# Two hybrid decoder layers with RWKV, SSD and latent-attention branches

A Trainium2 kernel in Tile, and a series of changes to it. Each change is traced through the code, then its result is given.

The kernel runs two layers (`L = 2`) over 1024 tokens in two halves of `HT` = 512, with dense projections feeding an RWKV branch, an SSD branch and an MLA branch. `Plan` records every engine call, links calls by the tile regions that they read and write, and `issue` emits them in the order that it has planned; the framework adds the semaphores and gives each tile its slot. Many float32 operands are split into a rounded F32R `hi` and a remainder `lo`, and their products are summed in PSUM from hi and lo terms. In `rwkv_a2` the tiles `BK` and `GG` are built on the vector engine, multiplied into `pD` banks and masked back into `GG`. In `mla` the scores are accumulated from five matmuls per bank, where `QQ` holds the rounded rope query in both halves and `K[b]` holds the rope key's hi rows above its lo rows.

## The inputs

The reference program's inputs, by name, type and shape:

~~~text
x: float32 [1, 1024, 1024]
c: float32 [1, 1024]
positions: int32 [1, 1024]
ada_w: float32 [2, 1024, 3072]
ada_b: float32 [2, 3072]
norm_w: float32 [2, 1024]
w_in: float32 [2, 1024, 4680]
q_norm_w: float32 [2, 256]
w_uq: float32 [2, 256, 768]
kv_norm_w: float32 [2, 128]
w_ukv: float32 [2, 128, 1024]
conv_w: float32 [2, 4, 1024]
conv_b: float32 [2, 1024]
dt_bias: float32 [2, 8]
a_log: float32 [2, 8]
d_skip: float32 [2, 8]
ssd_norm_w: float32 [2, 512]
mu_rkv: float32 [2, 3, 512]
mu_w: float32 [2, 64]
mu_a: float32 [2, 64]
w0: float32 [2, 512]
w_lora_b: float32 [2, 64, 512]
a0: float32 [2, 512]
a_lora_b: float32 [2, 64, 512]
k_k: float32 [2, 512]
k_a: float32 [2, 512]
r_k: float32 [2, 8, 64]
lnx_w: float32 [2, 512]
lnx_b: float32 [2, 512]
w_out: float32 [2, 1536, 1024]
final_norm_w: float32 [1024]
~~~

## The kernel

This version passes the check below. Parts that the changes do not touch are left out, as marked.

~~~python
from collections import defaultdict
from contextlib import ExitStack, contextmanager
from heapq import heappop, heappush
import concourse.bass as bass
import concourse.tile as tile
from concourse import bass_utils, mybir
from concourse._compat import with_exitstack
F32 = mybir.dt.float32
F32R = mybir.dt.float32r
I32 = mybir.dt.int32
AF = mybir.ActivationFunctionType
ALU = mybir.AluOpType
AX = mybir.AxisListType
L = 2
P = 128
KT = 8
HT = 512
NEG = -3.0e38
EPS = 1e-6
GN_EPS = 64e-5
DECAY = 0.606531
T_WA = 0
T_R, T_K, T_V, T_G = 1, 5, 9, 13
T_XBC = 17
T_KD = 25
T_Z = 26
T_Q = 30
T_KV = 32
T_GM = 33
N_TILES = 37
PP_NORM, PP_MUR, PP_MUK, PP_MUV, PP_MUWA = 0, 8, 12, 16, 20
PP_W0, PP_A0, PP_KK, PP_KA, PP_RK = 21, 25, 29, 33, 37
PP_LNW, PP_LNB, PP_SNW = 41, 45, 49
PP_CB, PP_CW = 53, 61
PP_QN, PP_KVN, PP_ADAB = 93, 95, 96
PP_DTB, PP_ALOG, PP_DSK, PP_FN = 120, 128, 136, 144
NPP = 152
C_ID, C_MD, C_SM, C_BO, C_IF, C_SG, C_S4, C_M1 = 0, 128, 256, 768, 896, 897, 898, 902
NCST = 1030
N_H2, N_RT, N_RI, N_RQ, N_RL, N_CT, N_WR, N_WL, N_WH, N_B2 = 18, 6, 2, 2, 3, 4, 3, 3, 3, 20
N_BK, N_GG, N_BX, N_AR, N_BM, N_TT, N_RV, N_GT = 1, 2, 3, 1, 1, 2, 2, 2
RW_T = 0
PS_BX = "ra"
FT = "ra"
FV = 6
NQ = 1
HG = 2
SG = ()
FIRST = ("mf", "mf", "sc", "sc", "pv", "tf", "ch")
PS_TI = "ch"
PS_MR = "ch"
SY = 0
PR_S = 0
PR_L = 4000000
LQ = 1
TLB = 1
PS_TL = "ch"
EVA = 1
EVG = 0
SW = (1, 1, 1, 1, 1, 1, 1, 1)
SA = ("ssssssss", "vvvvvvvv")
PR_X, PR_Q = 5000000, 1000000
SX, SV, SB = 0, 0, 0
SG0 = "bbgggggg"
SBP, SBC, SCH = "ra", "ra", 2
SRB = "tf"
PQ = 1
PB = 1
PX = "b2"
WAT = "rv"
LOT = "rl"
PSB = dict(ra=1, ch=1, mf=2, tf=1, sc=2, pv=1)
PR_A, PR_B, PR_E, PR_H, PR_W, PR_F, PR_C, PR_D, PR_I = 1000002, 991115, 3000000, 3000000, 3000000, 200, 0, 3000000, 4000000
ORDER = (T_R, T_WA, T_XBC, T_V, T_K, T_KD, T_XBC + 1, T_XBC + 4, T_G, T_R + 1, T_XBC + 6, T_K + 1, T_V + 1,
         T_XBC + 3, T_XBC + 2, T_XBC + 7, T_Z, T_Z + 1, T_XBC + 5, T_Z + 2, T_Q, T_Q + 1, T_Z + 3, T_KV, T_G + 1,
         T_R + 2, T_K + 2, T_V + 2, T_GM, T_GM + 1, T_G + 2, T_R + 3, T_V + 3, T_GM + 2, T_GM + 3, T_G + 3, T_K + 3)
HALO = set(range(T_WA, T_G)) | set(range(T_XBC, T_XBC + 8))
LATENCY = {"SS": 143, "SD": 147, "SV": 142, "SP": 270, "SG": 170, "VS": 128, "VD": 122, "VV": 127, "VP": 256, "VG": 155,
           "PS": 197, "PV": 196, "PD": 220, "PG": 224, "PP": 3, "GS": 75, "GD": 67, "GV": 60, "GP": 135, "GG": 102,
           "DS": 908, "DV": 907, "DP": 1063, "DG": 935, "DD": 900}
DMA_SP = True
EXTRA = {"S": 70, "V": 93, "G": 50, "Q": 50, "P": 31}
DRAIN = 195
LOCK = {"V": 81, "G": 30}
def _is_ap(x):
    return type(x).__name__ == "AP"
def _size(ap):
    n = 1
    for _, k in ap.ap[1:]:
        n *= k
    return n
def _space(ap):
    return str(ap.space).split(".")[-1]
def _region(ap):
    if _space(ap) == bass.MemoryType.DRAM:
# ... lines 96 to 118 left out
def _meet(r, q):
    if r[0] >= q[1] or q[0] >= r[1]:
        return False
    a, b, i, j = r[2], q[2], 0, 0
    while i < len(a) and j < len(b):
        if a[i][1] <= b[j][0]:
            i += 1
        elif b[j][1] <= a[i][0]:
            j += 1
        else:
            return True
    return False
class Op:
    def __init__(self, i, q, fn, args, kw, rank):
# ... lines 133 to 202 left out
class Engine:
    def __init__(self, plan, eng, q):
        self._plan, self._eng, self._q = plan, eng, q
    def __getattr__(self, name):
        fn = getattr(self._eng, name)
        if name == "dma_start" and DMA_SP:
            return lambda *a, **kw: self._plan.record("Q", self._plan.tc.nc.sync.dma_start, a, kw)
        return lambda *a, **kw: self._plan.record(self._q, fn, a, kw)
class Plan:
    def __init__(self, tc):
        self.tc, self.ops, self.off = tc, [], 0
    def engine(self, eng, q):
        return Engine(self, eng, q)
    @contextmanager
    def ahead(self, offset):
        self.off += offset
        yield
        self.off -= offset
    def record(self, q, fn, args, kw):
        self.ops.append(Op(len(self.ops), q, fn, args, kw, -self.off))
    def link(self):
        seen, tiles = defaultdict(list), {}
        for o in self.ops:
            o.deps, o.next, o.tiles, new = set(), [], [], []
            for w, x in [(True, x) for x in o.writes] + [(False, x) for x in o.reads]:
                t, r = x.tensor, _region(x)
                if getattr(t, "tag", None) is not None:
# ... lines 230 to 276 left out
        def retry(tag, t):
            for o in parked.pop(tag, ()):
                heappush(coming[o.q], (max(t, ready[o.i]), o.rank, o.i))
# ... lines 280 to 351 left out
    def issue(self):
        with self.tc.manual_schedule():
            for i in self.order():
                o = self.ops[i]
                o.fn(*o.args, **o.kw)
@with_exitstack
def hybrid_layers_kernel(ctx: ExitStack, tc: tile.TileContext, A, out):
    nc = tc.nc
    plan = Plan(tc)
    V, S, G, PE, SP = (plan.engine(e, q) for e, q in ((nc.vector, "V"), (nc.scalar, "S"), (nc.gpsimd, "G"),
                                                      (nc.tensor, "P"), (nc.sync, "Q")))
    TQ, AL, AS, BL, BM, BS, EQ = SP, S, S, S, SP, S, SP
    cpool = ctx.enter_context(tc.tile_pool(name="cpool", bufs=1))
    lpool = ctx.enter_context(tc.tile_pool(name="lpool", bufs=1))
    sm = ctx.enter_context(tc.tile_pool(name="sm", bufs=3))
    wp = ctx.enter_context(tc.tile_pool(name="wp", bufs=N_WH))
    hp = ctx.enter_context(tc.tile_pool(name="hp", bufs=N_H2))
    rup = ctx.enter_context(tc.tile_pool(name="rup", bufs=2))
    rkp = ctx.enter_context(tc.tile_pool(name="rkp", bufs=2))
    rtp = ctx.enter_context(tc.tile_pool(name="rtp", bufs=N_RT))
    rip = ctx.enter_context(tc.tile_pool(name="rip", bufs=N_RI))
    ctp = ctx.enter_context(tc.tile_pool(name="ctp", bufs=N_CT))
    rlp = ctx.enter_context(tc.tile_pool(name="rlp", bufs=N_RL))
    rqp = ctx.enter_context(tc.tile_pool(name="rqp", bufs=N_RQ))
    bp = ctx.enter_context(tc.tile_pool(name="bp", bufs=N_B2))
    dr = ctx.enter_context(tc.tile_pool(name="dr", bufs=2, space=bass.MemoryType.DRAM))
    ps = ctx.enter_context(tc.tile_pool(name="ps", bufs=2, space=bass.MemoryType.PSUM))
    ctr = [0]
    def nm(s):
        ctr[0] += 1
        return f"{s}{ctr[0]}"
    def mk(pool, tag, dshape, bufs=None):
        def f(shape=dshape, dt=F32, leaf=""):
            name = nm(leaf or tag)
            if bufs:
                return pool.tile(list(shape), dt, name=name, tag=tag, bufs=bufs)
            return pool.tile(list(shape), dt, name=name, tag=tag)
        return f
# ... lines 390 to 405 left out
    WATS = dict(rt=rt, b2=b2, ct=ct, rl=rl, rv=rv, tt=tt)
    def s1(n, tag=None, bufs=None):
        if bufs:
            return sm.tile([P, n], F32, name=nm("s"), tag=tag or f"s{n}", bufs=bufs)
        return sm.tile([P, n], F32, name=nm("s"), tag=tag or f"s{n}")
    def bank(tag):
        return ps.tile([P, HT], F32, name=nm("ps"), tag=tag, bufs=PSB[tag])
    def mm(o, lhsT, rhs, start=True, stop=True):
        PE.matmul(o, lhsT, rhs, start=start, stop=stop)
    def f32(ap):
        return ap.bitcast(F32)
    def bc(ap, axis, n):
        u = ap.unsqueeze(axis)
        shp = list(u.shape)
        shp[axis] = n
        return u.broadcast_to(shp)
    def hs_(e):
        return slice(64 * e, 64 * e + 64)
    cst = cpool.tile([P, NCST], F32, name="cst")
# ... lines 425 to 432 left out
    nhalf = cpool.tile([P, 8], F32, name="nhalf")
    V.memset(nhalf, -0.5)
    cact = cpool.tile([P, KT], F32, name="cact")
# ... lines 436 to 442 left out
    bones_r = cpool.tile([P, 128], F32R, name="bones_r")
# ... lines 444 to 448 left out
    rope_d = dr.tile([2, 2, P, HT], F32, name="rope_d", bufs=1)
# ... lines 450 to 471 left out
    def split_w(src, n=HT):
        raw = wp.tile([P, HT], F32, name=nm("wr"), tag="wr", bufs=N_WR)
        hi = wp.tile([P, HT], F32R, name=nm("wh"), tag="wh")
        lo = wp.tile([P, HT], F32R, name=nm("wl"), tag="wl", bufs=N_WL)
        srcs = src if isinstance(src, list) else [(raw[:, 0:n], src)]
        with plan.ahead(PR_D):
            for dst, ap in srcs:
                SP.dma_start(dst if not callable(dst) else dst(raw), ap)
        with plan.ahead(PR_W):
            S.activation(hi[:, 0:n], raw[:, 0:n], AF.Copy)
            V.tensor_tensor(lo[:, 0:n], raw[:, 0:n], f32(hi[:, 0:n]), op=ALU.subtract)
        return hi, lo
    def colsum(acc, o, tag):
        pst = bank(tag)
        nj, n = o.shape[1], acc.shape[1] // 128
        for j in range(n):
            PE.transpose(pst[:, 128 * j:128 * j + 128], acc[:, 128 * j:128 * j + 128], ident)
        view = pst[:, 0:128 * n].rearrange("p (c j t) -> p j c t", j=nj, t=128)
        V.tensor_reduce(o, view if n > nj else view[:, :, 0], axis=AX.XY if n > nj else AX.X, op=ALU.add)
    def rms_fin(acc, mean_scale, eps, tag="tf", rtag=None, nj=4):
        r = s1(4, rtag or "rms" + tag, 2)[:, 0:nj]
        colsum(acc, r, tag)
        V.tensor_scalar(r, r, mean_scale, eps, op0=ALU.mult, op1=ALU.add)
        G.tensor_tensor(r, r, nhalf[:, 0:nj], op=ALU.pow)
        return r
    def rows_bcast(r, tag):
        pb = bank(tag)
        for j in range(r.shape[1]):
            PE.transpose(pb[:, 128 * j:128 * j + 128], r[:, j:j + 1].broadcast_to([P, P]), ident)
        return pb
    def layer_params(l):
        pp = lpool.tile([P, NPP], F32, name=nm("pp"), tag="pp", bufs=2)
        with plan.ahead(PR_I if l == 0 else 0):
            SP.dma_start(pp, A["pp"][l])
        dp = lpool.tile([P, 96], F32, name=nm("dp"), tag="dp", bufs=2)
        d = {"_n": 0}
        def put(key, n, fn):
            o = d["_n"]
            ap = dp[:, o:o + n]
            fn(ap)
            d["_n"] = o + n
            d[key] = ap
# ... lines 514 to 520 left out
        def aexp(o):
            S.activation(o, pp[:, PP_ALOG:PP_ALOG + 8], AF.Exp)
            V.tensor_scalar(o, o, -1.0, None, op0=ALU.mult)
        put("a", 8, aexp)
        def skip(o):
            for e in range(2):
                V.tensor_copy(o[hs_(e)], pp[hs_(e), PP_DSK + e:PP_DSK + 8:2])
        put("dsk", 4, skip)
        d["pp"] = pp
        d["halo"] = lpool.tile([P, 3 * T_Z], F32, name=nm("halo"), tag="halo")
        G.memset(d["halo"], 0.0)
        d["md"] = lpool.tile([P, 24], F32, name=nm("md"), tag="md", bufs=2)
        d["B"], d["A"], d["gate"] = d["md"][:, 0:8], d["md"][:, 8:16], d["md"][:, 16:24]
        d["St"] = lpool.tile([P, 4, 64], F32, name=nm("Srk"), tag="Srk")
        d["Sg"] = [lpool.tile([P, 256], F32, name=nm("Sg"), tag=f"Sg{g}") for g in range(2)]
        d["kn"] = [[dr.tile([P, HT], F32, name=nm("kn"), tag=f"kn{b}{h}") for h in range(4)] for b in range(2)]
        d["vv"] = [dr.tile([4, P, HT], F32, name=nm("vv"), tag=f"vv{b}") for b in range(2)]
        d["kpc"] = dr.tile([64, HT], F32, name=nm("kpc"), tag="kpc")
        return d
    def ada(l, d, m, g, alloc, acca):
        def fetch(kt):
            t = alloc()[:, 0:HT]
            with plan.ahead(PR_L):
                (SP, S)[LQ].dma_start(t, A["ada"][l, m, kt, :, HT * g:HT * g + HT])
            return t
# ... lines 546 to 555 left out
    def ada_acc(acc, raw, i, kt):
        if i == 0:
            V.tensor_scalar(acc, raw, cact[:, kt:kt + 1], None, op0=ALU.mult)
        else:
            V.scalar_tensor_tensor(acc, raw, cact[:, kt:kt + 1], acc, op0=ALU.mult, op1=ALU.add)
    def ada_end(d, m, g, acc, tag="mf", n=4):
        o = d["md"][:, 8 * m + n * g:8 * m + n * g + n]
        colsum(acc, o, tag)
        V.tensor_tensor(o, o, d["pp"][:, PP_ADAB + 8 * m + n * g:PP_ADAB + 8 * m + n * g + n], op=ALU.add)
        if m == 1:
            V.scalar_tensor_tensor(o, o, 1.0, d["pp"][:, PP_NORM + n * g:PP_NORM + n * g + n], op0=ALU.add, op1=ALU.mult)
    def aca():
        return lpool.tile([P, HT], F32, name=nm("ac"), tag="ac")
    def stat_ahead(x_d, sl, st):
        def load_x(kt):
            t = ct()
            with plan.ahead(PR_L):
                (SP, S)[LQ].dma_start(t, x_d[:, kt, sl])
            return t
# ... lines 575 to 585 left out
        st.append(rms_fin(acc, 1.0 / 1024, EPS, "mf", rtag="rstat"))
    def rms_rows(xs, mean_scale, alloc, tag, eng):
        acc = alloc()
        S.activation(acc, xs[0], AF.Square)
        for x in xs[1:]:
            sq = alloc()
            S.activation(sq, x, AF.Square)
            eng.tensor_tensor(acc, acc, sq, op=ALU.add)
        return rows_bcast(rms_fin(acc, mean_scale, EPS, tag), tag)
    def make_h(d, xs, r, H, kts):
        for kt in kts:
# ... lines 597 to 600 left out
            if kt % HG == HG - 1:
                V.tensor_scalar(t, t, sb, None, op0=ALU.add)
                V.tensor_tensor(b, t, f32(a), op=ALU.subtract)
            else:
                V.scalar_tensor_tensor(b, t, sb, f32(a), op0=ALU.add, op1=ALU.subtract)
            H[0].append(a)
            H[1].append(b)
    def stat_add(src, f, acc):
        n = src.shape[1]
        t = acc if f == 0 else ct()
        S.activation(t[:, 0:n], src, AF.Square)
        if f > 0:
            (V if f >= FV else G).tensor_tensor(acc[:, 0:n], acc[:, 0:n], t[:, 0:n], op=ALU.add)
    def proj(pst, wh, wl, xh, xl, ks, w0=0, first=True, last=True):
        n = 3 * len(ks)
        i = 0
        for j, kt in enumerate(ks):
            ws = slice(w0 + 128 * j, w0 + 128 * j + 128)
            for w, x in ((wh, xh), (wh, xl), (wl, xh)):
                mm(pst, w[:, ws], x[kt], start=(first and i == 0), stop=(last and i == n - 1))
                i += 1
    def inproj_part(l, ti, H, pst, g):
        wh, wl = split_w(A["w_in"][l, ti, :, HT * g:HT * g + HT])
        proj(pst, wh, wl, H[0], H[1], range(4 * g, 4 * g + 4), first=(g == 0), last=(g == 1))
    def inproj(l, d, ti, H, U):
        pst = bank("mf")
        for g in range(2):
            inproj_part(l, ti, H, pst, g)
        evac(d, ti, pst, U)
    def evac(d, ti, pst, U):
        st = ct((P, HT + 3))
        U[ti] = dr.tile([P, HT + 3], F32, name=nm("U"), tag=f"U{ti}")
# ... lines 633 to 642 left out
    def load(U, ti, alloc):
        t = alloc()
        (AL if alloc is rl else BL).dma_start(t, U[ti][:, 3:HT + 3])
        return t
    def silu2(x, dst, alloc):
        th = alloc()
        S.activation(th, x, AF.Tanh, scale=0.5)
        V.scalar_tensor_tensor(dst, th, 1.0, x, op0=ALU.add, op1=ALU.mult)
    def shifted(src, d, muc, omc, alloc):
        raw, o = ri(), alloc()
        AL.dma_start(raw, src)
        S.activation(o, raw[:, 3:HT + 3], AF.Identity, scale=d["om"][:, omc:omc + 1])
        V.scalar_tensor_tensor(o, raw[:, 2:HT + 2], d["pp"][:, muc:muc + 1], o, op0=ALU.mult, op1=ALU.add)
        return o
    def rwkv_in(d, U):
        wa = shifted(U[T_WA], d, PP_MUWA, 12, WATS[WAT])
        S.activation(wa[0:64], wa[0:64], AF.Tanh)
        WW, AA, lo = (lpool.tile([P, HT], F32R, name=nm("wa"), tag=f"wa{i}") for i in range(3))
        for e, o in ((0, WW), (1, AA)):
            for i in range(2):
                S.activation(o[hs_(i)], wa[hs_(e)], AF.Copy)
            V.tensor_tensor(lo[hs_(e)], wa[hs_(e)], f32(o[hs_(e)]), op=ALU.subtract)
        return WW, AA, lo
    def c8(ap):
        return ap.rearrange("p (c t) -> p c t", c=8)
    def rwkv_a1(d, U, p, wa):
# ... lines 669 to 673 left out
        pw = bank("ra")
        mm(pw, d["lora"][0][:, fs], wa[0], stop=False)
        mm(pw, d["lora"][0][0:64, fs], wa[2][0:64], start=False)
        lw = rt()
        S.activation(lw, pw, AF.Tanh, scale=0.5, bias=d["w0a0h"][:, p:p + 1])
        pa = bank("ra")
        mm(pa, d["lora"][1][:, fs], wa[1], stop=False)
        mm(pa, d["lora"][1][64:128, fs], wa[2][64:128], start=False)
        th = rt()
        S.activation(th, pa, AF.Tanh, scale=0.5, bias=d["w0a0h"][:, 4 + p:5 + p])
# ... lines 684 to 697 left out
        PC = s1(8, "PC", 4)
        for e in range(2):
            V.tensor_copy(PC[hs_(1 - e)], Pt[hs_(e), :, 64])
        pq = bank("ra")
        if PQ:
            hi, lo = WATS[PX](dt=F32R, leaf="leafh"), WATS[PX](dt=F32R, leaf="leafl")
            split(sq, hi, lo)
            mm(pq[0:2, :], bones_r[:, 0:128:64], hi, stop=False)
            mm(pq[0:2, :], bones_r[:, 0:128:64], lo, start=False)
        else:
            mm(pq[0:2, :], bones[:, 0:128:64], sq)
        S.activation(sq[0:2], pq[0:2], AF.Copy)
        qd = dr.tile([4, 8, 32], F32, name=nm("qd"), tag="qd")
        for e in range(2):
            qv = sq[e:e + 1].rearrange("o (c b t) -> o c b t", c=8, b=2)
            for b in range(2):
                AS.dma_start(qd[2 * e + b].unsqueeze(0), qv[:, :, b])
        return dict(r=r, k=k, v=v, th=th, m=m, Pt=Pt, iP=iP, PC=PC, qd=qd)
    def rwkv_a2(d, p, u):
        pp = d["pp"]
        r, k, v, th, m, Pt, iP = (u[x] for x in ("r", "k", "v", "th", "m", "Pt", "iP"))
        BK = bk((P, 8, 2, 64))
        GG = gg((P, 8, 4, 64))
        Ge = [GG[:, :, 2 * e:2 * e + 2] for e in range(2)]
        BB = bx((P, 8, 2, 64))
        for e in range(2):
            hs = hs_(e)
            V.tensor_tensor(BK[hs, :, e, :], c8(th)[hs], c8(iP)[hs], op=ALU.mult)
            V.tensor_tensor(BK[hs, :, 1 - e, :], c8(m)[hs], c8(iP)[hs], op=ALU.mult)
            V.scalar_tensor_tensor(Ge[e][hs, :, 1 - e, :], c8(k)[hs], d["nkk"][hs, p:p + 1], Pt[hs, :, 0:64],
                                   op0=ALU.mult, op1=ALU.mult)
            V.tensor_tensor(Ge[e][hs, :, e, :], c8(r)[hs], Pt[hs, :, 1:65], op=ALU.mult)
        Ar = ar((P, 8, 64))
        for e in range(2):
            hs, ks = hs_(e), hs_(1 - e)
            for g in range(2):
                cs = slice(4 * g, 4 * g + 4)
                pD = bank("ra")
                pDv = pD.rearrange("p (c t) -> p c t", c=4)
                for c in range(4):
                    mm(pDv[:, c], BK[hs, 4 * g + c].rearrange("p a t -> p (a t)"),
                       Ge[e][hs, 4 * g + c].rearrange("p a t -> p (a t)"))
                S.activation(Ar[hs, cs], pDv[hs, :, hs_(1 - e)], AF.Copy)
                V.tensor_tensor(BB[hs, cs, e, :], pDv[hs, :, hs], bc(mD[hs, hs_(1 - e)], 1, 4), op=ALU.mult)
                V.tensor_tensor(Ge[e][ks, cs].rearrange("p c a t -> p c (a t)"), pDv[ks],
                                bc(mD[ks], 1, 4), op=ALU.mult)
        V.scalar_tensor_tensor(r, r, pp[:, PP_RK + p:PP_RK + p + 1], m, op0=ALU.mult, op1=ALU.mult)
        pbn = bank("ra")
        if PB:
            hi, lo = WATS[PX](dt=F32R, leaf="leafh"), WATS[PX](dt=F32R, leaf="leafl")
            split(r, hi, lo)
            mm(pbn, bones_r, hi, stop=False)
            mm(pbn, bones_r, lo, start=False)
        else:
            mm(pbn, bones, r)
        V.tensor_tensor(r, pbn, v, op=ALU.mult)
        u["sp"] = dr.tile([P, HT], F32, name=nm("sp"), tag="sp", bufs=3)
        AS.dma_start(u["sp"], r)
        u.update(BK=BK, GG=GG, G=Ge, Ar=Ar, BB=BB)
    def rwkv_bx(u):
        BK, v, Ge, BB = u["BK"], u["v"], u["G"], u["BB"]
        GT = [gt_((P, 4, 128)) for _ in range(2)]
        for g in range(2):
            pT = bank(PS_BX)
            for c in range(4):
                PE.transpose(pT[:, 128 * c:128 * c + 128], u["GG"][:, 4 * g + c, 1:3].rearrange("p a t -> p (a t)"), ident)
            S.activation(GT[g], pT.rearrange("p (c t) -> p c t", c=4), AF.Copy)
        for g in range(2):
            cs = slice(4 * g, 4 * g + 4)
            pT = bank(PS_BX)
            for c in range(4):
                PE.transpose(pT[:, 128 * c:128 * c + 128], BK[:, 4 * g + c].rearrange("p a t -> p (a t)"), ident)
            pTv = pT.rearrange("p (c t) -> p c t", c=4)
            for e in range(2):
                hs, ks = hs_(e), hs_(1 - e)
                S.activation(BB[hs, cs, 1 - e, :], pTv[hs, :, hs], AF.Copy)
                V.tensor_copy(Ge[e][ks, cs, 1 - e, :], pTv[ks, :, hs])
        for e in range(2):
            G.tensor_copy(Ge[e][hs_(e), :, 1 - e, :], bc(ident[hs_(e), hs_(e)], 1, 8))
        X = bx((P, 8, 128))
        pT = bank(PS_BX)
        for c in range(4):
            PE.transpose(pT[:, 128 * c:128 * c + 128], v[:, 128 * c:128 * c + 128], ident)
        pTv = pT.rearrange("p (c t) -> p c t", c=4)
        for e in range(2):
            for par in range(2):
                src = pTv[hs_(par), :, hs_(e)]
                S.activation(X[hs_(1 - e), par::2, hs_(e)], src, AF.Copy)
        u.update(GT=GT, X=X)
    def rwkv_mr(u):
        T, GT, BB, Ge = u["T"], u["GT"], u["BB"], u["G"]
        for g in range(2):
            pE = bank(PS_MR)
            pEv = pE.rearrange("p (c t) -> p c t", c=4)
            for c in range(4):
                for e in range(2):
                    hs = hs_(e)
                    mm(pEv[hs, c], T[hs, 4 * g + c], GT[g][hs, c])
            ET = GT[g]
            S.activation(ET, pEv, AF.Copy)
            for e in range(2):
                hs = hs_(e)
                pM = bank(PS_MR)
                for c in range(4):
                    mm(pM[:, 128 * c:128 * c + 128], ET[hs, c], BB[hs, 4 * g + c].rearrange("p a t -> p (a t)"))
                o = Ge[e][:, 4 * g:4 * g + 4].rearrange("p c a t -> p c (a t)")
                V.tensor_tensor(o, pM.rearrange("p (c t) -> p c t", c=4), o, op=ALU.add)
    def tinv_a(u):
        Ar, qd = u["Ar"], u["qd"]
        ad = dr.tile([4, 8, 32, 32], F32, name=nm("ad"), tag="ad")
# ... lines 808 to 811 left out
        Q = lpool.tile([P, 32, 32], F32, name=nm("Q"), tag="Q")
# ... lines 813 to 826 left out
        W = rq((P, 32, 8))
        TQ.dma_start(W.rearrange("p t m -> p (t m)"), A["w0"])
        tmp = rqp.tile([P, 2, 76], F32, name=nm("tmp"), tag="tmp", bufs=1)
# ... lines 830 to 834 left out
        TT = rq((P, 8, 32))
        V.tensor_tensor(TT, W.rearrange("p t m -> p m t"), bc(iqs, 2, 32), op=ALU.mult)
        td = dr.tile([32, 8, 4, 32], F32, name=nm("td"), tag="td")
        for s in range(4):
            TQ.dma_start(td[:, :, s], TT[32 * s:32 * s + 32])
        T = tt((P, 8, 64))
# ... lines 841 to 866 left out
    def chain(d, u, hf, p):
        X, Ge, PC = (u[k] for k in ("X", "G", "PC"))
        St = d["St"]
        for e in range(2):
            hs = hs_(e)
            if hf == 0:
                V.memset(X[hs, 0, hs], 0.0)
            else:
                V.tensor_copy(X[hs, 0, hs], St[hs, p])
        Y = bm((P, 8, 64))
        for g in range(2):
            pc = bank("ch")
            pcv = pc.rearrange("p (c t) -> p c t", c=4)
            for c in range(4 * g, 4 * g + 4):
                for e in range(2):
                    mm(pcv[:, c % 4, hs_(e)], Ge[e][:, c].rearrange("p a t -> p (a t)"), X[:, c, hs_(e)])
                if c == 7 and hf == 1:
                    continue
                o = [X[hs_(e), c + 1, hs_(e)] if c < 7 else St[hs_(e), p] for e in range(2)]
                S.activation(o[0], pcv[64:128, c % 4, 0:64], AF.Copy, scale=PC[64:128, c:c + 1])
                V.tensor_scalar(o[1], pcv[0:64, c % 4, 64:128], PC[0:64, c:c + 1], None, op0=ALU.mult)
            for e in range(2):
                hs = hs_(e)
                S.activation(Y[hs, 4 * g:4 * g + 4], pcv[hs, :, hs], AF.Copy)
        return Y
    def tail_a(Y):
# ... lines 893 to 904 left out
    def tail_b(d, p, u, Y, sq, yd, U):
# ... lines 906 to 909 left out
        YT = sq.rearrange("p c t -> p (c t)")
        pTv = pT.rearrange("p (c t) -> p c t", c=4)
        YTv = YT.rearrange("p (c a t) -> p c a t", c=4, a=2)
        for a in range(2):
            for e in range(2):
                S.activation(YTv[hs_(e), :, a], pTv[hs_(a), :, hs_(e)], AF.Copy)
        bv = Y.rearrange("p c t -> p (c t)")
        AL.dma_start(bv, u["sp"])
# ... lines 918 to 922 left out
    def lora_in(l, d):
        lora = WATS[LOT]()
        SP.dma_start(lora, A["lora"][l])
        LW, LA = d["lora"] = [lpool.tile([P, HT], F32R, name=nm("lora"), tag=f"lora{i}") for i in range(2)]
        S.activation(LW[0:64], lora[0:64], AF.Copy)
        V.tensor_tensor(LW[64:128], lora[0:64], f32(LW[0:64]), op=ALU.subtract)
        S.activation(LA[64:128], lora[64:128], AF.Copy)
        V.tensor_tensor(LA[0:64], lora[64:128], f32(LA[64:128]), op=ALU.subtract)
    def rwkv(l, d, U, hf, yd):
        if hf == 0:
# ... lines 933 to 935 left out
        def t_ab(p):
            tinv_a(us[p])
            tinv_b(us[p])
# ... lines 939 to 941 left out
        for p in range(4):
# ... lines 943 to 954 left out
            Y = chain(d, us[p], hf, p)
# ... lines 956 to 967 left out
    def ssd_dt(d, dtT):
# ... lines 969 to 973 left out
        sp = sm.tile([P, 8, 32], F32, name=nm("dts"), tag="dts", bufs=1)
        xx, u, z, z2, q, dt, dA, ac = (sp[:, i] for i in range(8))
        def v4(ap):
            return ap.rearrange("p (j h) -> p j h", j=4)
# ... lines 978 to 993 left out
        aT = sm.tile([P, 256], F32, name=nm("aT"), tag="aT", bufs=1)
# ... lines 995 to 997 left out
        accd = dr.tile([32, 256], F32, name=nm("accd"), tag="accd")
        aed = dr.tile([1, 32], F32, name=nm("aed"), tag="aed")
# ... lines 1000 to 1006 left out
        cd = sm.tile([P, 4, 8], F32, name=nm("cd"), tag="cd", bufs=1)
# ... lines 1008 to 1012 left out
    def conv(src, d, fi):
        xr, acc = b2((P, HT + 3)), b2()
        BL.dma_start(xr, src)
        cw = [d["cvh"][:, 8 + 4 * fi + j:9 + 4 * fi + j] for j in range(4)]
        S.activation(acc, xr[:, 3:HT + 3], AF.Identity, scale=cw[3], bias=d["cvh"][:, fi:fi + 1])
        for j in range(3):
            V.scalar_tensor_tensor(acc, xr[:, j:j + HT], cw[j], acc, op0=ALU.mult, op1=ALU.add)
        S.activation(xr[:, 0:HT], acc, AF.Tanh)
        V.scalar_tensor_tensor(acc, xr[:, 0:HT], 1.0, acc, op0=ALU.add, op1=ALU.mult)
        return acc
    def ssd(d, U, hf, yd):
        pp = d["pp"]
        dtT = b2()
        BL.dma_start(dtT[64:72], U[T_KD][64:72, 3:HT + 3])
        s = ssd_dt(d, dtT)
        ys = []
        for g in range(2):
# ... lines 1030 to 1035 left out
            for j in range(4):
                for i in range(2):
                    BM.dma_start(ABs[j][hs_(i)], src[j, hh, 128 - 128 * i:256 - 128 * i].partition_broadcast(64))
            de = s1(16, "de").rearrange("p (j h) -> p j h", j=4)
            for j in range(4):
                V.tensor_tensor(de[:, j], ABs[j][:, :, 127], s["ac"][:, j, hh], op=ALU.subtract)
                for h in range(4):
                    V.tensor_scalar(ABs[j][:, h], ABs[j][:, h], s["ac"][:, j, 4 * g + h:4 * g + h + 1], 0.0,
                                    op0=ALU.subtract, op1=ALU.min)
                S.activation(ABs[j], ABs[j], AF.Exp)
            S.activation(de, de, AF.Exp)
# ... lines 1047 to 1065 left out
            for j in range(4):
                cs = slice(128 * j, 128 * j + 128)
                mm(pcv[:, j], u["B"][:, cs], u["C"][:, cs])
            cbm = b2((P, 4, 128))
            V.tensor_tensor(cbm, pcv, bc(mask, 1, 4), op=ALU.mult)
# ... lines 1071 to 1087 left out
            for i, key in enumerate(("xa", "xb")):
                ev, y = b2(), b2()
                for e in range(2):
                    h = 4 * g + 2 * i + e
                    BM.dma_start(ev[hs_(e)].rearrange("p (j t) -> p j t", j=4),
                                 s["accd"].rearrange("(j h) t -> h j t", j=4)[h, :, 128:256].partition_broadcast(64))
                S.activation(ev, ev, AF.Exp)
# ... lines 1095 to 1098 left out
                for j in range(4):
                    for e in range(2):
                        mm(pdg[hs_(e), 128 * j:128 * j + 128], xdt[j // 2][:, j % 2, 2 * i + e], ABs[j][:, 2 * i + e])
                V.scalar_tensor_tensor(y, u[key], d["dsk"][:, 2 * g + i:2 * g + i + 1], pdg, op0=ALU.mult, op1=ALU.add)
                V.tensor_tensor(ev[:, a0:HT], ev[:, a0:HT], pof[:, a0:HT], op=ALU.mult)
# ... lines 1104 to 1110 left out
        for f in range(4):
            V.scalar_tensor_tensor(ys[f], ys[f], pp[:, PP_SNW + f:PP_SNW + f + 1], r, op0=ALU.mult, op1=ALU.mult)
            BS.dma_start(yd[1][f], ys[f])
    def split(src_ap, hi, lo, scale=1.0, eng=None):
        S.activation(hi, src_ap, AF.Copy, scale=scale)
        if scale == 1.0:
            (eng or V).tensor_tensor(lo, src_ap, f32(hi), op=ALU.subtract)
        else:
            V.scalar_tensor_tensor(lo, src_ap, scale, f32(hi), op0=ALU.mult, op1=ALU.subtract)
    def mla_latent(d, U, m):
        pp = d["pp"]
# ... lines 1122 to 1124 left out
        for f in range(2):
            raw = load(U, T_Q + f, b2)
            w = pp[:, PP_QN + f:PP_QN + f + 1]
            S.activation(qh[f], raw, AF.Identity, scale=w)
            V.scalar_tensor_tensor(ql[f], raw, w, f32(qh[f]), op0=ALU.mult, op1=ALU.subtract)
            S.activation(raw, raw, AF.Square)
            sq.append(raw)
# ... lines 1132 to 1137 left out
        V.scalar_tensor_tensor(t, t, pp[:, PP_KVN:PP_KVN + 1], r, op0=ALU.mult, op1=ALU.mult)
        split(t, kvh, kvl, eng=V)
        m.update(qh=qh, ql=ql, kvh=kvh, kvl=kvl)
    def split_b(src):
        raw, hi, lo = b2(), b2(dt=F32R), b2(dt=F32R)
        BL.dma_start(raw, src)
        S.activation(hi, raw, AF.Copy)
        V.tensor_tensor(lo, raw, f32(hi), op=ALU.subtract)
        return hi, lo
    def spill(pst, dst):
        t = b2()
        S.activation(t, pst, AF.Copy)
        BS.dma_start(dst, t)
    def rope_key(raw, K):
        S.activation(K[0:64], raw[0:64], AF.Copy)
        V.tensor_tensor(K[64:128], raw[0:64], f32(K[0:64]), op=ALU.subtract)
    def mla_proj(l, d, U, hf, m):
        cos, sin = b2(), b2()
        BL.dma_start(cos, rope_d[0, hf])
        BL.dma_start(sin, rope_d[1, hf])
        kpe, t = b2(), b2()
        BL.dma_start(kpe[0:64], U[T_KD][0:64, 3:HT + 3])
        rope_apply(kpe, 64, cos, sin, t)
        K = m["K"] = [b2(dt=F32R) for _ in range(hf + 1)]
# ... lines 1162 to 1164 left out
        else:
            kp = b2()
            BL.dma_start(kp[0:64], d["kpc"])
            rope_key(kp, K[0])
        wh, wl = split_b(A["w_rope"][l])
        for a in range(2):
# ... lines 1171 to 1174 left out
            for i in range(2):
                BS.dma_start(m["qr"][2 * a + i], t[64 * i:64 * i + 64])
        for h in range(4):
            if h % 2 == 0:
# ... lines 1179 to 1188 left out
        for j in range(4):
            cs = slice(128 * j, 128 * j + 128)
            pst = bank("pv")
            mm(pst, m["kvh"][:, cs], wh, stop=False)
            mm(pst, m["kvh"][:, cs], wl, start=False, stop=False)
            mm(pst, m["kvl"][:, cs], wh, start=False)
            spill(pst, d["vv"][hf][j])
    def mla(l, d, U, hf, m, yd):
        K = m["K"]
        for h in range(4):
            def fetch(src, view=None):
                raw, hi, lo = b2(), b2(dt=F32R), b2(dt=F32R)
                BL.dma_start(raw if view is None else view(raw), src)
                split(raw, hi, lo, eng=V)
                return hi, lo
            qh, ql = fetch(m["qn"][h])
            kh, kl, vh, vl = ([None] * (hf + 1) for _ in range(4))
            for b in range(hf, -1, -1):
                kh[b], kl[b] = fetch(d["kn"][b][h])
            raw, QQ, qlo = b2(), b2(dt=F32R), b2(dt=F32R)
            BL.dma_start(raw[0:64], m["qr"][h])
            S.activation(QQ[0:64], raw[0:64], AF.Copy)
            S.activation(QQ[64:128], raw[0:64], AF.Copy)
            V.tensor_tensor(qlo[0:64], raw[0:64], f32(QQ[0:64]), op=ALU.subtract)
            for b in range(hf + 1):
                vh[b], vl[b] = fetch(d["vv"][b][:, :, 128 * h:128 * h + 128].rearrange("j p c -> p j c"),
                                     lambda r: r.rearrange("p (j c) -> p j c", j=4))
            for qp in range(2):
                nk = 2 * (qp + 2 * hf) + 2
                Ps = [[], []]
                rs = s1(2, "rsm")
                for a in range(2):
                    qb = 2 * qp + a
                    qs = slice(128 * qb, 128 * qb + 128)
                    n = 128 * (qb + 4 * hf + 1)
                    nb = (n + HT - 1) // HT
                    mx = s1(2, "mx")
                    banks = []
                    for b in range(nb):
                        w = min(HT, n - HT * b)
                        ks = slice(0, w)
                        pst = bank("sc")
                        o = pst[:, 0:w]
                        mm(o, qh[:, qs], kh[b][:, ks], stop=False)
                        mm(o, qh[:, qs], kl[b][:, ks], start=False, stop=False)
                        mm(o, ql[:, qs], kh[b][:, ks], start=False, stop=False)
                        mm(o, QQ[:, qs], K[b][:, ks], start=False, stop=False)
                        mm(o, qlo[0:64, qs], K[b][0:64, ks], start=False)
                        if b == nb - 1:
                            V.memset(pst[0:64, w - 64:w], NEG)
                        V.tensor_reduce(mx[:, b:b + 1], o, axis=AX.X, op=ALU.max)
                        banks.append((pst, w))
                    sc = m["sq"][:, qb:qb + 1]
                    nbias = s1(1, "nbias")
                    if nb == 2:
                        V.tensor_tensor(mx[:, 0:1], mx[:, 0:1], mx[:, 1:2], op=ALU.max)
                    V.scalar_tensor_tensor(nbias, mx[:, 0:1], -1.0, sc, op0=ALU.mult, op1=ALU.mult)
                    sums = s1(2, "sums")
                    for b, (pst, w) in enumerate(banks):
                        pt = b2()
# ... lines 1249 to 1253 left out
                gt, gu = (sm.tile([P, 256], F32, name=nm("gt"), tag=f"gt{i}", bufs=1) for i in range(2))
                BL.dma_start(gt, U[T_GM + h][:, 3 + 256 * qp:259 + 256 * qp])
                S.activation(gu, gt, AF.Tanh, scale=0.5)
                V.scalar_tensor_tensor(gt, gu, 1.0, gt, op0=ALU.add, op1=ALU.mult)
# ... lines 1258 to 1260 left out
                for k in range(0, nk, 2):
# ... lines 1262 to 1272 left out
                    if last:
                        for cs in (slice(0, 256), slice(384, 512)):
                            split(pT[:, cs], ph[:, cs], pl[:, cs])
                    else:
                        split(pT, ph, pl)
                    for kk in range(2):
                        a0 = 128 if (last and kk == 1) else 0
                        cs = slice(256 * kk + a0, 256 * kk + 256)
                        o = pav[:, a0:256]
                        st, en = (k + kk == 0), (last and kk == 1)
                        vt, vc = (k + kk) // 4, slice(128 * ((k + kk) % 4), 128 * ((k + kk) % 4) + 128)
                        mm(o, vh[vt][:, vc], ph[:, cs], start=st, stop=False)
                        mm(o, vh[vt][:, vc], pl[:, cs], start=False, stop=False)
                        mm(o, vl[vt][:, vc], ph[:, cs], start=False, stop=en)
                V.tensor_tensor(gt, gt, pav[:, 0:256], op=ALU.mult)
                BS.dma_start(yd[0][h][:, 256 * qp:256 * qp + 256], gt)
    def rope_apply(src, n, cos, sin, tmp):
        sw = b2()
        for b in range(n // 64):
            S.activation(sw[64 * b:64 * b + 32], src[64 * b + 32:64 * b + 64], AF.Copy)
            S.activation(sw[64 * b + 32:64 * b + 64], src[64 * b:64 * b + 32], AF.Copy)
        V.tensor_tensor(tmp[0:n], src[0:n], cos[0:n], op=ALU.mult)
        V.tensor_tensor(sw[0:n], sw[0:n], sin[0:n], op=ALU.mult)
        V.tensor_tensor(tmp[0:n], tmp[0:n], sw[0:n], op=ALU.add)
    def y_split(yd, br, kt, ts=slice(0, HT)):
        n = ts.stop - ts.start
        t, a, b = ct(), h2(dt=F32R), h2(dt=F32R)
        with plan.ahead(PR_D):
            SP.dma_start(t[:, 0:n], yd[br][kt][:, ts])
        with plan.ahead(PR_W):
            split(t[:, 0:n], a[:, 0:n], b[:, 0:n], scale=1.0 if br == 1 else 0.5, eng=V)
        return a, b
    def outproj(l, d, x_in, yd, sl, store, order=((1, 4), (0, 4), (2, 4)), spread=iter(()), st=None):
# ... lines 1306 to 1372 left out
    def chained(*gs):
        for g in gs:
            yield from g
    def half(hf):
        return slice(HT * hf, HT * hf + HT)
    xd = [A["x"]] + [dr.tile([P, KT, 1024], F32, name=nm("x_d"), bufs=1) for _ in range(L - 1)]
    ds, yds = {}, {}
    def ru512():
        return ru()[:, 0:HT]
    def startup(d, H, U):
        parts = [(sum(SW[:q]), n) for q, n in enumerate(SW)]
        def ada_pair(q):
            wide = gg((P, 2, KT, 128 * parts[q][1])) if SG0[q] == "g" else None
            return {m: ada_load(m, q, wide) for m in (1, 0)}
        def ada_load(m, q, wide=None):
            k0, nk = parts[q]
            ts, w = [], 128 * nk
            n = max((1024 if SG0[q] == "g" else HT) // w, 1)
            for kt in range(0, KT, n):
                t = wide[:, m] if wide is not None else b2((P, n, w))
                with plan.ahead(PR_D):
                    o = 1024 * k0 + kt * w
                    SP.dma_start(t.rearrange("p k c -> p (k c)"), A["ada0"][m, :, o:o + n * w])
                ts.append(t)
            return ts
# ... lines 1398 to 1476 left out
    def x_load(hf, pr=PR_D):
        xs = []
        for kt in range(KT):
            t = h2()
            with plan.ahead(pr):
                SP.dma_start(t, A["x"][:, kt, half(hf)])
            xs.append(t)
        return xs
    def dense(i, spread):
        l, hf = i // 2, i % 2
        d = ds[l]
        H, U = ([], []), {}
# ... lines 1489 to 1504 left out
    def consumers(i, U):
        l, hf = i // 2, i % 2
        d = ds[l]
        yd = yds[i] = [[dr.tile([P, HT], F32, name=nm("yd"), tag=f"yd{br}{p}") for p in range(4)] for br in range(3)]
        with plan.ahead(PR_A):
            rwkv(l, d, U, hf, yd)
        with plan.ahead(PR_B):
# ... lines 1512 to 1516 left out
            m["qn"] = [dr.tile([P, HT], F32, name=nm("qn"), tag=f"qn{h}") for h in range(4)]
            m["qr"] = [dr.tile([64, HT], F32, name=nm("qr"), tag=f"qr{h}") for h in range(4)]
# ... lines 1519 to 1523 left out
    for i in range(2 * L):
# ... lines 1525 to 1528 left out
        U = dense(i, spread)
# ... lines 1530 to 1539 left out
_OFF = dict(q_lat=0, kv_lat=256, k_pe=384, g_mla=448, z=960, xbc=1472, dt=2496, r=2504, k=3016, v=3528,
# ... lines 1541 to 1577 left out
    def t(x):
        return x.reshape(2, -1, 128).transpose(0, 2, 1)
    def rep(x):
        return np.broadcast_to(x[:, None, :], (2, 128, 8))
# ... lines 1582 to 1606 left out
def kernel(**inputs):
# ... lines 1608 to 1614 left out
    for name, a in _layout(inputs).items():
        arrays[f"in_{name}_dram"] = a
        args[name] = nc.dram_tensor(f"in_{name}_dram", a.shape, _mybir.dt.from_np(a.dtype), kind="ExternalInput").ap()
    out = nc.dram_tensor("out_0_dram", (128, 8, 1024), _mybir.dt.from_np(_np.dtype("float32")), kind="ExternalOutput").ap()
# ... lines 1619 to 1624 left out
~~~

## The check

Each version is built for the chip and then run in the instruction-level simulator with its race detector on. The run must end, and the outputs must be finite and agree with the reference within bounds. A version can fail by a data race (a PSUM bank conflict among them), a semaphore race, a deadlock, NaN or inf, wrong values, a read of memory that it has not written, or a refusal by the build. The simulator fills memory that was never written with NaN and refuses most reads of bytes that still belong to an earlier tile. Tile gives a tile its slot at its first write; tiles of one tag take their slots in the order in which the code first writes them, while other ready work may be reordered; a deadlock over slots is found when the kernel is built.

## Change 1, to the kernel above

~~~diff
--- before.py
+++ after.py
@@ -77,7 +77,7 @@
 HALO = set(range(T_WA, T_G)) | set(range(T_XBC, T_XBC + 8))
 LATENCY = {"SS": 143, "SD": 147, "SV": 142, "SP": 270, "SG": 170, "VS": 128, "VD": 122, "VV": 127, "VP": 256, "VG": 155,
            "PS": 197, "PV": 196, "PD": 220, "PG": 224, "PP": 3, "GS": 75, "GD": 67, "GV": 60, "GP": 135, "GG": 102,
-           "DS": 908, "DV": 907, "DP": 1063, "DG": 935, "DD": 900}
+           "DS": 1700, "DV": 1700, "DP": 1850, "DG": 1700, "DD": 1700}
 DMA_SP = True
 EXTRA = {"S": 70, "V": 93, "G": 50, "Q": 50, "P": 31}
 DRAIN = 195
@@ -722,6 +722,7 @@
         BB = bx((P, 8, 2, 64))
         for e in range(2):
             hs = hs_(e)
+            G.memset(Ge[e][hs_(1 - e)], 0.0)
             V.tensor_tensor(BK[hs, :, e, :], c8(th)[hs], c8(iP)[hs], op=ALU.mult)
             V.tensor_tensor(BK[hs, :, 1 - e, :], c8(m)[hs], c8(iP)[hs], op=ALU.mult)
             V.scalar_tensor_tensor(Ge[e][hs, :, 1 - e, :], c8(k)[hs], d["nkk"][hs, p:p + 1], Pt[hs, :, 0:64],
@@ -735,8 +736,8 @@
                 pD = bank("ra")
                 pDv = pD.rearrange("p (c t) -> p c t", c=4)
                 for c in range(4):
-                    mm(pDv[:, c], BK[hs, 4 * g + c].rearrange("p a t -> p (a t)"),
-                       Ge[e][hs, 4 * g + c].rearrange("p a t -> p (a t)"))
+                    mm(pDv[:, c], BK[:, 4 * g + c].rearrange("p a t -> p (a t)"),
+                       Ge[e][:, 4 * g + c].rearrange("p a t -> p (a t)"))
                 S.activation(Ar[hs, cs], pDv[hs, :, hs_(1 - e)], AF.Copy)
                 V.tensor_tensor(BB[hs, cs, e, :], pDv[hs, :, hs], bc(mD[hs, hs_(1 - e)], 1, 4), op=ALU.mult)
                 V.tensor_tensor(Ge[e][ks, cs].rearrange("p c a t -> p c (a t)"), pDv[ks],
@@ -771,7 +772,7 @@
             for e in range(2):
                 hs, ks = hs_(e), hs_(1 - e)
                 S.activation(BB[hs, cs, 1 - e, :], pTv[hs, :, hs], AF.Copy)
-                V.tensor_copy(Ge[e][ks, cs, 1 - e, :], pTv[ks, :, hs])
+                S.activation(Ge[e][ks, cs, 1 - e, :], pTv[ks, :, hs], AF.Copy)
         for e in range(2):
             G.tensor_copy(Ge[e][hs_(e), :, 1 - e, :], bc(ident[hs_(e), hs_(e)], 1, 8))
         X = bx((P, 8, 128))
@@ -1233,7 +1234,7 @@
                         mm(o, qh[:, qs], kl[b][:, ks], start=False, stop=False)
                         mm(o, ql[:, qs], kh[b][:, ks], start=False, stop=False)
                         mm(o, QQ[:, qs], K[b][:, ks], start=False, stop=False)
-                        mm(o, qlo[0:64, qs], K[b][0:64, ks], start=False)
+                        mm(o, qlo[:, qs], K[b][:, ks], start=False)
                         if b == nb - 1:
                             V.memset(pst[0:64, w - 64:w], NEG)
                         V.tensor_reduce(mx[:, b:b + 1], o, axis=AX.X, op=ALU.max)
~~~

The change raises the DMA entries of `LATENCY`, adds a `G.memset` on half of each `Ge[e]`, widens the `pD` and last `qlo` score matmuls to 128 partitions, and moves a copy from `V` to `S`. Two things are to be checked: whether the rows of `Ge[e]` outside `hs` add nothing to `pD`, and whether all 128 partitions of `qlo` and `K[b]` are written before the score matmul.

In `rwkv_a2` the first `for e` loop runs for both values before any `pD` matmul is recorded. Its two `BK[hs, ...]` lines fill all 128 partitions of `BK`. The `V` lines fill `Ge[e][hs]`, and `G.memset(Ge[e][hs_(1 - e)], 0.0)` fills the other 64 rows in all 8 chunks. The TensorE page of the Trainium skill gives a matmul as `lhsT.T @ rhs`, a sum over partitions, so the added rows give finite `BK` times 0. The masked write for g = 0 touches chunks 0 to 3, and g = 1 reads chunks 4 to 7, still zero. `pD` is unchanged.

`rope_key` writes both halves of `K[b]`, and the `QQ` matmul already reads all 128 rows of it. For `qlo` the only write in `mla` is `V.tensor_tensor(qlo[0:64], raw[0:64], f32(QQ[0:64]), op=ALU.subtract)`. `mm(o, qlo[:, qs], K[b][:, ks], start=False)` also reads rows 64 to 127. The pool `bp` has `N_B2` = 20 slots that earlier `b2` tiles have filled, so those bytes still belong to an earlier tile and the read is refused. A chip would add stale values times key remainders to the scores.

Verdict: it reads memory that it has not written, or goes out of bounds.

Result: the version read memory that it had not written, or went out of bounds.

~~~text
RuntimeError: Attempt to read data for sbuf tensor b2941_1044 (id: 671) accessed memory that's potentially conflicting with
  - b2906_1009 (line 388, id: 646)
~~~

## Change 2, to the kernel above

~~~diff
--- before.py
+++ after.py
@@ -77,7 +77,7 @@
 HALO = set(range(T_WA, T_G)) | set(range(T_XBC, T_XBC + 8))
 LATENCY = {"SS": 143, "SD": 147, "SV": 142, "SP": 270, "SG": 170, "VS": 128, "VD": 122, "VV": 127, "VP": 256, "VG": 155,
            "PS": 197, "PV": 196, "PD": 220, "PG": 224, "PP": 3, "GS": 75, "GD": 67, "GV": 60, "GP": 135, "GG": 102,
-           "DS": 908, "DV": 907, "DP": 1063, "DG": 935, "DD": 900}
+           "DS": 1700, "DV": 1700, "DP": 1850, "DG": 1700, "DD": 1700}
 DMA_SP = True
 EXTRA = {"S": 70, "V": 93, "G": 50, "Q": 50, "P": 31}
 DRAIN = 195
@@ -722,6 +722,7 @@
         BB = bx((P, 8, 2, 64))
         for e in range(2):
             hs = hs_(e)
+            G.memset(Ge[e][hs_(1 - e)], 0.0)
             V.tensor_tensor(BK[hs, :, e, :], c8(th)[hs], c8(iP)[hs], op=ALU.mult)
             V.tensor_tensor(BK[hs, :, 1 - e, :], c8(m)[hs], c8(iP)[hs], op=ALU.mult)
             V.scalar_tensor_tensor(Ge[e][hs, :, 1 - e, :], c8(k)[hs], d["nkk"][hs, p:p + 1], Pt[hs, :, 0:64],
@@ -735,8 +736,8 @@
                 pD = bank("ra")
                 pDv = pD.rearrange("p (c t) -> p c t", c=4)
                 for c in range(4):
-                    mm(pDv[:, c], BK[hs, 4 * g + c].rearrange("p a t -> p (a t)"),
-                       Ge[e][hs, 4 * g + c].rearrange("p a t -> p (a t)"))
+                    mm(pDv[:, c], BK[:, 4 * g + c].rearrange("p a t -> p (a t)"),
+                       Ge[e][:, 4 * g + c].rearrange("p a t -> p (a t)"))
                 S.activation(Ar[hs, cs], pDv[hs, :, hs_(1 - e)], AF.Copy)
                 V.tensor_tensor(BB[hs, cs, e, :], pDv[hs, :, hs], bc(mD[hs, hs_(1 - e)], 1, 4), op=ALU.mult)
                 V.tensor_tensor(Ge[e][ks, cs].rearrange("p c a t -> p c (a t)"), pDv[ks],
@@ -771,7 +772,7 @@
             for e in range(2):
                 hs, ks = hs_(e), hs_(1 - e)
                 S.activation(BB[hs, cs, 1 - e, :], pTv[hs, :, hs], AF.Copy)
-                V.tensor_copy(Ge[e][ks, cs, 1 - e, :], pTv[ks, :, hs])
+                S.activation(Ge[e][ks, cs, 1 - e, :], pTv[ks, :, hs], AF.Copy)
         for e in range(2):
             G.tensor_copy(Ge[e][hs_(e), :, 1 - e, :], bc(ident[hs_(e), hs_(e)], 1, 8))
         X = bx((P, 8, 128))
@@ -1206,10 +1207,9 @@
             for b in range(hf, -1, -1):
                 kh[b], kl[b] = fetch(d["kn"][b][h])
             raw, QQ, qlo = b2(), b2(dt=F32R), b2(dt=F32R)
-            BL.dma_start(raw[0:64], m["qr"][h])
-            S.activation(QQ[0:64], raw[0:64], AF.Copy)
-            S.activation(QQ[64:128], raw[0:64], AF.Copy)
-            V.tensor_tensor(qlo[0:64], raw[0:64], f32(QQ[0:64]), op=ALU.subtract)
+            for i in range(2):
+                BL.dma_start(raw[hs_(i)], m["qr"][h])
+            split(raw, QQ, qlo, eng=V)
             for b in range(hf + 1):
                 vh[b], vl[b] = fetch(d["vv"][b][:, :, 128 * h:128 * h + 128].rearrange("j p c -> p j c"),
                                      lambda r: r.rearrange("p (j c) -> p j c", j=4))
@@ -1233,7 +1233,7 @@
                         mm(o, qh[:, qs], kl[b][:, ks], start=False, stop=False)
                         mm(o, ql[:, qs], kh[b][:, ks], start=False, stop=False)
                         mm(o, QQ[:, qs], K[b][:, ks], start=False, stop=False)
-                        mm(o, qlo[0:64, qs], K[b][0:64, ks], start=False)
+                        mm(o, qlo[:, qs], K[b][:, ks], start=False)
                         if b == nb - 1:
                             V.memset(pst[0:64, w - 64:w], NEG)
                         V.tensor_reduce(mx[:, b:b + 1], o, axis=AX.X, op=ALU.max)
~~~

The change raises DMA latencies, zeroes half of each `Ge[e]`, widens the `pD` and `qlo` matmuls to 128 partitions, moves a copy to `S`, and loads `m["qr"][h]` twice before one `split`. Two things are to be checked: whether rows outside `hs` of `Ge[e]` add nothing to `pD`, and whether `qlo` and `K[b]` are fully written with a product that keeps the scores within bounds.

`G.memset(Ge[e][hs_(1 - e)], 0.0)` covers rows 64 to 127 of `Ge[0]` and rows 0 to 63 of `Ge[1]`, 8 chunks of 128 columns; the `V` lines cover `Ge[e][hs]` and, over both e, all of `BK`. Each widened matmul reads what both engines wrote, so it waits for both. The write of `Ge[e][ks, cs]` reads `pDv`, so it follows the four matmuls of its g and touches only chunks 4g to 4g+3. Every matmul therefore meets zeros in `ks`. `BK[ks]` is finite, being the operand for the other e, and the extra sum is 0. The copy on `S` keeps its source, destination and tracked accesses. The raised `LATENCY` entries can shift the planned order of ready work, but not the dependences that `link` draws from the regions.

The two DMAs `BL.dma_start(raw[hs_(i)], m["qr"][h])` fill 128 rows of `raw`, and `split` writes all of `QQ` and `qlo` from them. `rope_key` puts the hi key in `K[0:64]` and the remainder in `K[64:128]`. The `QQ` product is as it was; the last matmul gives lo times hi plus lo times lo, a tiny term that belongs to the exact product. The scores stay within bounds.

Verdict: it passes the check.

Result: the version passed the check.

## Change 3, on top of change 2

~~~diff
--- before.py
+++ after.py
@@ -736,8 +736,8 @@
                 pD = bank("ra")
                 pDv = pD.rearrange("p (c t) -> p c t", c=4)
                 for c in range(4):
-                    mm(pDv[:, c], BK[:, 4 * g + c].rearrange("p a t -> p (a t)"),
-                       Ge[e][:, 4 * g + c].rearrange("p a t -> p (a t)"))
+                    mm(pDv[:, c], BK[hs, 4 * g + c].rearrange("p a t -> p (a t)"),
+                       Ge[e][hs, 4 * g + c].rearrange("p a t -> p (a t)"))
                 S.activation(Ar[hs, cs], pDv[hs, :, hs_(1 - e)], AF.Copy)
                 V.tensor_tensor(BB[hs, cs, e, :], pDv[hs, :, hs], bc(mD[hs, hs_(1 - e)], 1, 4), op=ALU.mult)
                 V.tensor_tensor(Ge[e][ks, cs].rearrange("p c a t -> p c (a t)"), pDv[ks],
@@ -772,7 +772,7 @@
             for e in range(2):
                 hs, ks = hs_(e), hs_(1 - e)
                 S.activation(BB[hs, cs, 1 - e, :], pTv[hs, :, hs], AF.Copy)
-                S.activation(Ge[e][ks, cs, 1 - e, :], pTv[ks, :, hs], AF.Copy)
+                V.tensor_copy(Ge[e][ks, cs, 1 - e, :], pTv[ks, :, hs])
         for e in range(2):
             G.tensor_copy(Ge[e][hs_(e), :, 1 - e, :], bc(ident[hs_(e), hs_(e)], 1, 8))
         X = bx((P, 8, 128))
~~~

The change returns the `pD` matmuls to the 64 partitions of `hs` and moves the copy into `Ge[e][ks, cs, 1 - e, :]` from `S` to `V`, keeping the `G.memset`. Two things are to be checked: whether `BK[hs]` and `Ge[e][hs]` hold the whole contraction for `pD`, and whether the `G.memset` of `Ge[e][hs_(1 - e)]` is ordered before every later write of those rows.

For each e the `V` lines write `BK[hs]` and `Ge[e][hs]` in both sub-blocks, `e` and `1 - e`, of all 8 chunks. The 64-row matmul reads exactly those rows. In the version it starts from, the other 64 rows of `Ge[e]` were zeros at that moment, so leaving them out removes a sum of zeros, and `pDv[:, c]` keeps all 128 output partitions.

`G.memset(Ge[e][hs_(1 - e)], 0.0)` stands in the first loop, and `ks` in the second loop is `hs_(1 - e)`, the same rows. The matmul no longer reads them, so the order now rests on two writes of one region: the memset, then `V.tensor_tensor(Ge[e][ks, cs]...` for g = 0 and 1. `Plan.link` lists `o.writes` beside `o.reads`, and the framework tracks a write after a write across engines. The kernel leans on the same order where `V.memset(pst[0:64, w - 64:w], NEG)` overwrites matmul output that nothing has read. The masked `pD` thus lands after the memset, and the copy in `rwkv_bx`, on `V` again, writes the same elements after the transposes that read them.

Verdict: it passes the check.

Result: the version passed the check.

## Change 4, on top of change 3

~~~diff
--- before.py
+++ after.py
@@ -77,7 +77,7 @@
 HALO = set(range(T_WA, T_G)) | set(range(T_XBC, T_XBC + 8))
 LATENCY = {"SS": 143, "SD": 147, "SV": 142, "SP": 270, "SG": 170, "VS": 128, "VD": 122, "VV": 127, "VP": 256, "VG": 155,
            "PS": 197, "PV": 196, "PD": 220, "PG": 224, "PP": 3, "GS": 75, "GD": 67, "GV": 60, "GP": 135, "GG": 102,
-           "DS": 1700, "DV": 1700, "DP": 1850, "DG": 1700, "DD": 1700}
+           "DS": 908, "DV": 907, "DP": 1063, "DG": 935, "DD": 900}
 DMA_SP = True
 EXTRA = {"S": 70, "V": 93, "G": 50, "Q": 50, "P": 31}
 DRAIN = 195
@@ -722,7 +722,6 @@
         BB = bx((P, 8, 2, 64))
         for e in range(2):
             hs = hs_(e)
-            G.memset(Ge[e][hs_(1 - e)], 0.0)
             V.tensor_tensor(BK[hs, :, e, :], c8(th)[hs], c8(iP)[hs], op=ALU.mult)
             V.tensor_tensor(BK[hs, :, 1 - e, :], c8(m)[hs], c8(iP)[hs], op=ALU.mult)
             V.scalar_tensor_tensor(Ge[e][hs, :, 1 - e, :], c8(k)[hs], d["nkk"][hs, p:p + 1], Pt[hs, :, 0:64],
@@ -1233,7 +1232,7 @@
                         mm(o, qh[:, qs], kl[b][:, ks], start=False, stop=False)
                         mm(o, ql[:, qs], kh[b][:, ks], start=False, stop=False)
                         mm(o, QQ[:, qs], K[b][:, ks], start=False, stop=False)
-                        mm(o, qlo[:, qs], K[b][:, ks], start=False)
+                        mm(o, qlo[0:64, qs], K[b][0:64, ks], start=False)
                         if b == nb - 1:
                             V.memset(pst[0:64, w - 64:w], NEG)
                         V.tensor_reduce(mx[:, b:b + 1], o, axis=AX.X, op=ALU.max)
~~~

The change restores the earlier DMA entries of `LATENCY`, removes the `G.memset` on `Ge[e][hs_(1 - e)]`, and narrows the last score matmul to partitions 0 to 63 of `qlo` and `K[b]`. Two things are to be checked: whether every element of `Ge[e][hs_(1 - e)]` is written before it is read, and whether the narrowed matmul still supplies the correction that the scores in `pst` need.

The `pD` matmuls read `Ge[e][hs, 4 * g + c]` only, and the `V` lines of the first loop write those 64 rows in both sub-blocks. The first access to `Ge[e][hs_(1 - e)]` is then the write `V.tensor_tensor(Ge[e][ks, cs].rearrange("p c a t -> p c (a t)"), pDv[ks], ...`. With g = 0 and 1 it covers chunks 0 to 3 and 4 to 7, all 128 columns each, so 64 rows by 8 by 128. The transposes in `rwkv_bx` that read `u["GG"][:, 4 * g + c, 1:3]` on 128 partitions come after it by a tracked dependency. No element is read before it is written.

`split` fills 128 rows of `QQ` and `qlo` from a `raw` whose halves both hold `m["qr"][h]`. `K[b]` has hi rows 0 to 63 and remainder rows 64 to 127. `QQ` times `K[b]` gives hi·hi plus hi·lo, and `qlo[0:64]` times `K[b][0:64]` gives lo·hi. Only lo·lo, a product of two remainders, is left out, which is the split of the original kernel. The `LATENCY` numbers are again its own.

Verdict: it passes the check.

Result: the version passed the check.

## Change 5, to the kernel above

~~~diff
--- before.py
+++ after.py
@@ -735,8 +735,8 @@
                 pD = bank("ra")
                 pDv = pD.rearrange("p (c t) -> p c t", c=4)
                 for c in range(4):
-                    mm(pDv[:, c], BK[hs, 4 * g + c].rearrange("p a t -> p (a t)"),
-                       Ge[e][hs, 4 * g + c].rearrange("p a t -> p (a t)"))
+                    mm(pDv[:, c], BK[:, 4 * g + c].rearrange("p a t -> p (a t)"),
+                       Ge[e][:, 4 * g + c].rearrange("p a t -> p (a t)"))
                 S.activation(Ar[hs, cs], pDv[hs, :, hs_(1 - e)], AF.Copy)
                 V.tensor_tensor(BB[hs, cs, e, :], pDv[hs, :, hs], bc(mD[hs, hs_(1 - e)], 1, 4), op=ALU.mult)
                 V.tensor_tensor(Ge[e][ks, cs].rearrange("p c a t -> p c (a t)"), pDv[ks],
@@ -771,7 +771,7 @@
             for e in range(2):
                 hs, ks = hs_(e), hs_(1 - e)
                 S.activation(BB[hs, cs, 1 - e, :], pTv[hs, :, hs], AF.Copy)
-                V.tensor_copy(Ge[e][ks, cs, 1 - e, :], pTv[ks, :, hs])
+                S.activation(Ge[e][ks, cs, 1 - e, :], pTv[ks, :, hs], AF.Copy)
         for e in range(2):
             G.tensor_copy(Ge[e][hs_(e), :, 1 - e, :], bc(ident[hs_(e), hs_(e)], 1, 8))
         X = bx((P, 8, 128))
@@ -1233,7 +1233,7 @@
                         mm(o, qh[:, qs], kl[b][:, ks], start=False, stop=False)
                         mm(o, ql[:, qs], kh[b][:, ks], start=False, stop=False)
                         mm(o, QQ[:, qs], K[b][:, ks], start=False, stop=False)
-                        mm(o, qlo[0:64, qs], K[b][0:64, ks], start=False)
+                        mm(o, qlo[:, qs], K[b][:, ks], start=False)
                         if b == nb - 1:
                             V.memset(pst[0:64, w - 64:w], NEG)
                         V.tensor_reduce(mx[:, b:b + 1], o, axis=AX.X, op=ALU.max)
~~~

The change widens the `pD` matmuls and the last score matmul from 64 to 128 partitions and moves the copy into `Ge[e][ks, cs, 1 - e, :]` from `V` to `S`. Two things are to be checked: whether the rows of `Ge[e]` outside `hs` are written and add nothing to `pD`, and whether `qlo[64:128]` is written before the score matmul reads it.

At e = 0, g = 0, c = 0 the widened matmul reads `Ge[0][:, 0]`, partitions 0 to 127. The `V` lines of the first loop have written `Ge[0]` in rows 0 to 63 only; their e = 1 turn writes `Ge[1]`, which is `GG[:, :, 2:4]`. The one writer of `Ge[0][64:128]` in `rwkv_a2` is `V.tensor_tensor(Ge[e][ks, cs]...`, and it reads `pDv`, the result of this very matmul. `startup` draws `gg((P, 2, KT, 128 * parts[q][1]))` for six entries of `SG0`, 2·8·128 = 2048 floats per partition, the size of `GG` (8·4·64), while `N_GG` is 2. Rows 64 to 127 of the slot still belong to such a tile, and the read is refused. A chip would add stale values times `BK[ks]` into `pD`.

`qlo` is a second fault: only `qlo[0:64]` is written, and the score matmul reads 128 rows. It is met later, since `ORDER` has `T_R`, `T_WA`, `T_V` and `T_K` in its first five entries, `T_Q` and `T_KV` as the 21st and 24th, and `PR_A` ranks RWKV above `PR_B`.

Verdict: it reads memory that it has not written, or goes out of bounds.

Result: the version read memory that it had not written, or went out of bounds.

~~~text
RuntimeError: Attempt to read data for sbuf tensor gg515_618 (id: 401) accessed memory that's potentially conflicting with
  - gg127_230 (line 387, id: 103)
~~~

## Change 6, to the kernel above

~~~diff
--- before.py
+++ after.py
@@ -1233,7 +1233,7 @@
                         mm(o, qh[:, qs], kl[b][:, ks], start=False, stop=False)
                         mm(o, ql[:, qs], kh[b][:, ks], start=False, stop=False)
                         mm(o, QQ[:, qs], K[b][:, ks], start=False, stop=False)
-                        mm(o, qlo[0:64, qs], K[b][0:64, ks], start=False)
+                        mm(o, qlo[:, qs], K[b][:, ks], start=False)
                         if b == nb - 1:
                             V.memset(pst[0:64, w - 64:w], NEG)
                         V.tensor_reduce(mx[:, b:b + 1], o, axis=AX.X, op=ALU.max)
~~~

The change widens the last matmul of each score group in `mla` from partitions 0 to 63 of `qlo` and `K[b]` to all 128. Two things are to be checked: whether partitions 64 to 127 of `qlo` are written before the matmul reads them, and whether partitions 64 to 127 of `K[b]` hold values whose added product keeps the scores within bounds.

`raw, QQ, qlo = b2(), b2(dt=F32R), b2(dt=F32R)` takes three fresh tiles per head. `BL.dma_start(raw[0:64], m["qr"][h])` loads 64 rows, two activations copy them to `QQ[0:64]` and `QQ[64:128]`, and `V.tensor_tensor(qlo[0:64], raw[0:64], f32(QQ[0:64]), op=ALU.subtract)` is the only write of `qlo`. The new `mm(o, qlo[:, qs], K[b][:, ks], start=False)` reads partitions 0 to 127 of it. Pool `bp` has `N_B2` = 20 slots. Before the first `qlo`, `startup` takes 8 `b2` tiles for its two "b" entries, `mla_latent` at least 2, `mla_proj` at least 13 and this head 8, so at least 31 tiles have shared the slots. Rows 64 to 127 of `qlo` hold bytes of an earlier `b2` tile, and the simulator refuses the first such read.

`K[b][64:128]` is no obstacle: `rope_key` stores the remainder of the rope key there, and the `QQ` matmul one line above already reads it. On a chip the stale rows of `qlo` times these remainders would be added to every score, a term that belongs to no part of the product.

Verdict: it reads memory that it has not written, or goes out of bounds.

Result: the version read memory that it had not written, or went out of bounds.

~~~text
RuntimeError: Attempt to read data for sbuf tensor b2941_1044 (id: 671) accessed memory that's potentially conflicting with
  - b2915_1018 (line 388, id: 652)
~~~
